# A change to a kernel

A Trainium2 kernel in raw Bass. Each change is traced through the code before it is run; then its result is given, and at the end why.

## The inputs

From the reference program:

~~~python
D_MODEL = 1024
BATCH = 1
SEQ = 2048
DEPTH = 1
D_MIX = D_MODEL
ATTN_WIDTH = D_MIX // 2
SSM_WIDTH = D_MIX - ATTN_WIDTH
QK_NOPE_DIM = 128
QK_ROPE_DIM = 64
V_HEAD_DIM = 128
N_ATTN_HEADS = ATTN_WIDTH // V_HEAD_DIM
Q_RANK = D_MODEL // 4
KV_RANK = D_MODEL // 8
ROPE_THETA = 10000.0
Q_BLOCK = 128
SSM_GROUP_CH = 16
SSM_GROUPS = SSM_WIDTH // SSM_GROUP_CH
SSM_STATE = 64
DT_MIN = 1e-3
DT_MAX = 1e-1
EPS = 1e-6
SPLITS = (Q_RANK, KV_RANK, QK_ROPE_DIM, ATTN_WIDTH, SSM_WIDTH, SSM_WIDTH)
D_IN = sum(SPLITS)
CTX_LEN = 256
GRID_W = 64
HEAD_DIM = 64
ATTN_HEADS = 8
ATTN_KV_HEADS = 2
GQA_GROUP = ATTN_HEADS // ATTN_KV_HEADS
RET_HEADS = 4
RET_QK_DIM = 64
RET_V_DIM = 128
ATTN_WIDTH_2 = ATTN_HEADS * HEAD_DIM
RET_WIDTH = RET_HEADS * RET_V_DIM
MIX_WIDTH = ATTN_WIDTH_2 + RET_WIDTH
PROJ_SIZES = (ATTN_WIDTH_2, ATTN_KV_HEADS * HEAD_DIM, ATTN_KV_HEADS * HEAD_DIM,
              RET_HEADS * RET_QK_DIM, RET_HEADS * RET_QK_DIM, RET_WIDTH, RET_WIDTH)
N_GROUPS = 4
def setup_inputs(seed=0):
    out = dict(first_inputs(seed))
    for name, value in second_inputs(seed + 1).items():
        if name != "x":
            out[name + "_2"] = value
    return out
def setup_inputs(seed=0):
    import zlib
    import numpy as np
    out = dict(_drawn_inputs(seed))
    spreads = {}
    factors = {'s5_lam_re': 64.0,
     'b_glu': 8.0,
     'ctx_2': 4.735,
     'c_ctx_2': 4.066,
     'b_ada_2': 6.044,
     'norm1_g_2': 5.173,
     'attn_q_norm_2': 8.0,
     'attn_k_norm_2': 8.0,
     'ret_gn_g_2': 8.0,
     'ret_gn_b_2': 8.0,
     'norm2_g_2': 4.031,
     'moe_b_grp_2': 8.0,
     'moe_b_exp_2': 27.973}
    for name, (base, spread) in spreads.items():
        noise = np.random.default_rng([zlib.crc32(name.encode()), seed]).standard_normal(out[name].shape)
        drawn = base * np.exp(spread * noise) if base else spread * noise
        out[name] = jnp.asarray(drawn.astype(out[name].dtype))
    for name, factor in factors.items():
        out[name] = (out[name] * factor).astype(out[name].dtype)
    return out
~~~

## The kernel

This version passes the check below. Parts that the changes do not touch are left out, as marked.

~~~python
import math
from contextlib import ExitStack
import numpy as np
import concourse.bass as bass
from concourse import mybir
F32 = mybir.dt.float32
I32 = mybir.dt.int32
F32R = mybir.dt.float32r
ALU = mybir.AluOpType
ACT = mybir.ActivationFunctionType
AX_X = mybir.AxisListType.X
ds = bass.ds
P = 128
BANK = 512
DM = 1024
KC = DM // P
SEQ = 2048
NT = SEQ // P
EPS = 1e-6
QR, KVR, RD = 256, 128, 64
H1, DN, DV = 4, 128, 128
# ... lines 22 to 34 left out
def bcast(ap, shape):
    return ap.to_broadcast(shape)
class Tile:
    def __init__(self, i, b, n):
        self.i, self.b, self.n, self.first = i, b, n, isinstance(i, int) and i == 0
    def before(self):
        return Tile(self.i - 1, 1 - self.b, self.n if self.b else self.n - 1)
    def tokens(self):
        return ds(self.i * P, P)
def tile_at(i):
    return Tile(i, i % 2, i // 2)
def tiles(eng, n, body, last=1, up=None):
    body(tile_at(0))
    if up:
        up()
    turns = (n - 1 - last) // 2
    assert 1 + 2 * turns + last == n
    with eng.Fori(0, turns) as j:
        body(Tile(2 * j + 1, 1, j))
        body(Tile(2 * j + 2, 0, j + 1))
    for i in range(n - last, n):
        body(tile_at(i))
# ... lines 57 to 66 left out
class Kit:
    def __init__(self, nc, ctx, stage, spent):
        self.nc, self.ctx, self.stage, self.sems = nc, ctx, stage, []
        self.spent, self.cleared = spent, []
        ctx.callback(self.release)
    def clear_spent(self, pool):
        while self.spent:
            pool.sem_clear(self.spent[0])
            self.cleared.append(self.spent.pop(0))
    def release(self):
        for sem in self.cleared:
            self.nc.release_semaphore(sem)
        self.spent.extend(self.sems)
    def sb(self, name, shape, dt=F32):
        return self.ctx.enter_context(self.nc.sbuf_tensor(f"{self.stage}_{name}", shape, dt))
    def ps(self, name, shape=(P, BANK), dt=F32):
        return self.ctx.enter_context(self.nc.psum_tensor(f"{self.stage}_{name}", list(shape), dt))
    def sem(self, name):
        self.sems.append(self.nc.alloc_semaphore(f"{self.stage}_{name}"))
        return self.sems[-1]
# ... lines 87 to 144 left out
        pA, pB, pC, pD, pE, pF = (k.ps(f"p{n}") for n in "ABCDEF")
# ... lines 146 to 150 left out
        S = {n: k.sem(n) for n in names}
        x_loaded, stored_1, stored_2 = ([k.sem(f"{n}{b}") for b in range(2)] for n in ("x_loaded", "stored_1_", "stored_2_"))
        w_cols = [(0, ZC)] + [(ZC + n * AW, ZC + (n + 1) * AW) for n in range(3)]
        w_loaded = [k.sem(f"w_loaded{n}") for n in range(4)]
        block = ctx.enter_context(nc.Block())
# ... lines 156 to 162 left out
        def _(pool):
            k.clear_spent(pool)
        @block.sync
        def _(sp):
            def wait(sem, value):
                sp.wait_ge(sem, value)
                sp.sem_inc(S["sp_turn"], 1)
# ... lines 170 to 601 left out
            rope_copies(tile_at(NT - 1))
# ... lines 603 to 609 stand in the diff
        nk = key_tiles * P
        groups = [(g, min(4, key_tiles - 4 * g)) for g in range((key_tiles + 3) // 4)]
# ... lines 612 to 614 left out
        KH = [k.sb(f"KH{n}", [P, nk], F32R) for n in range(len(key_sets))]
        KL = [k.sb(f"KL{n}", [P, nk], F32R) for n in range(len(key_sets))]
        V = k.sb("V", [P, key_tiles, out.shape[1] if nope else KA])
# ... lines 618 to 620 left out
        QH, QL = ([k.sb(f"{n}{b}", [P, heads, P], F32R) for b in range(2)] if nope else None for n in ("QH", "QL"))
        PR = [k.sb(f"PR{b}", [P, nk]) for b in range(2)]
        PT = k.sb("PT", [P, key_tiles, P])
        OB = [k.sb(f"OB{b}", [P, heads * dv]) for b in range(2)]
        top, bias, total, inverse = ([k.sb(f"{n}{b}", [P, 1]) for b in range(2)] for n in ("top", "bias", "total", "inverse"))
        sums = [k.sb(f"sums{b}", [P, banks]) for b in range(2)]
# ... lines 627 to 638 stand in the diff
        v_loaded = [k.sem(f"v_loaded{n}") for n in range(len(value_loads))]
        stored = [k.sem(f"stored{b}") for b in range(2)]
        block = ctx.enter_context(nc.Block())
        def unit(t, h):
            return t.i * heads + h
        def before(t, h):
            return (t, h - 1) if h else (t.before(), heads - 1)
        def new_sets(h):
            return range(sets_of_head(h - 1) if h else 0, sets_of_head(h))
        @block.sync
        def _(sp):
            wait = waiting_sp(sp, S["sp_turn"])
# ... lines 651 to 656 stand in the diff
                    if n >= 2:
                        sp.wait_ge(S["k_split"], n - 1)
                        sp.wait_ge(S["k_split_dve"], n - 1)
                    for rows, src in key_sets[n]:
                        sp.dma_start(KX[n % 2][rows, :], src).then_inc(k_loaded[n], 16)
                for dst, src in value_loads[v_done:parts_of_head(h)]:
                    sp.dma_start(dst, src).then_inc(v_loaded[v_done], 16)
# ... lines 664 to 675 stand in the diff
            def store(t):
                wait(S["o_ready"], (t.i + 1) * heads)
                sp.dma_start(out[t.tokens(), :], OB[t.b][:]).then_inc(stored[t.b], 16)
            tiles(sp, NT, tile, last=3)
# ... lines 680 to 684 left out
        def _(pool):
# ... lines 686 to 692 left out
                pool.tensor_tensor(QP[t.b][RD:P], RQ[RD:P, 0], QT[RD:P, 0], ALU.subtract).then_inc(S["q_split"], 1)
            def low_keys(h):
                for n in new_sets(h):
                    pool.wait_ge(S["k_high"], n + 1)
                    pool.tensor_tensor(KL[n][:, pool_keys], KX[n % 2][:, pool_keys], KT[:, pool_keys], ALU.subtract).then_inc(S["k_split"], 1)
            k.clear_spent(pool)
            low_queries(tile_at(0))
            pool.wait_ge(S["q_split"], 1)
# ... lines 701 to 709 stand in the diff
                u = unit(t, h)
                m = groups[g][1]
                if g == 0 and h == 0:
                    pe.wait_ge(S["q_split"], t.i + 1)
                if g == 0 and t.first:
                    pe.wait_ge(S["k_split"], sets_of_head(h))
                    pe.wait_ge(S["k_split_dve"], sets_of_head(h))
# ... lines 717 to 723 left out
                for n, (q, keys) in enumerate(products):
                    mm = pe.matmul(pS[:, g, 0:m * P], q[:, h, :], keys[:, g * BANK:g * BANK + m * P],
# ... lines 726 to 741 left out
            def apply(t, h, g):
# ... lines 743 to 749 left out
                for j in range(groups[g][1]):
                    jj = 4 * g + j
                    mm = pe.matmul(pO[:, 0:dv], PT[:, jj, :], values(V, h, jj), start=jj == 0, stop=jj == key_tiles - 1)
# ... lines 753 to 757 left out
            def of_unit_before(steps, t, h):
                pt, ph = before(t, h)
                for what, g in steps:
                    if what is turn:
# ... lines 762 to 774 stand in the diff
        def _(act):
            def move(t, h):
                u = unit(t, h)
                for g in act_moves:
                    m = groups[g][1]
                    act.wait_ge(S["t_ps"], u * banks + g + 1)
                    act.activation(PT[:, 4 * g:4 * g + m, :].rearrange("p a b -> p (a b)"), pT[g % 2][:, 0:m * P], ACT.Copy).then_inc(S["act_moved"], 1)
            def exps(t, h, b):
# ... lines 783 to 786 left out
                for g, m in groups:
                    act.activation(PR[b][:, g * BANK:g * BANK + m * P], pS[:, g, 0:m * P], ACT.Exp, bias=bias[b][:], scale=scale,
                                   accum_out=sums[b][:, g:g + 1]).then_inc(S["p_ready"], 1)
            def tile(t):
                for h in range(heads):
# ... lines 792 to 797 stand in the diff
        def _(dve):
# ... lines 799 to 816 left out
                dve.tensor_reduce(total[b][:], sums[b][:], AX_X, ALU.add).then_inc(S["total_ready"], 1)
# ... lines 818 to 823 left out
                dve.tensor_scalar(OB[t.b][:, h * dv:(h + 1) * dv], pO[:, 0:dv], inverse[b][:], None, ALU.mult).then_inc(S["o_ready"], 1)
# ... lines 825 to 833 left out
            def high_keys(h):
                for n in new_sets(h):
                    dve.wait_ge(k_loaded[n], 16 * len(key_sets[n]))
# ... lines 837 to 839 left out
                    high_part(dve, KT[:], KX[n % 2][:]).then_inc(S["k_masked"], 1)
# ... lines 841 to 850 stand in the diff
                    for g in range(banks):
# ... lines 852 to 855 left out
                    if t.first and h + 1 < heads:
# ... lines 857 to 861 left out
            tiles(dve, NT, tile)
# ... lines 863 to 869 stand in the diff
        v = D["v"].rearrange("(n p) d -> p n d", p=P)
        return [(V[:, :, h * DV:(h + 1) * DV], v[:, :, h * DV:(h + 1) * DV]) for h in range(H1)]
    def load_query(sp, q, tok, sem):
        sp.dma_start(q[:, 1], D["qn"].rearrange("(h p) t -> p h t", p=P)[:, :, tok]).then_inc(sem, 16)
# ... lines 874 to 880 stand in the diff
    HD2 = 2 * HG
    with ExitStack() as ctx:
        k = Kit(nc, ctx, "s5", C["spent"])
        d_col = k.sb("d_col", [P, NG])
        RING = 3
        X = [k.sb(f"X{b}", [P, HG, NCH]) for b in range(RING)]
        TV, TU = ([k.sb(f"{n}{b}", [P, len(TABLES), HG, POWERS, GC]) for b in range(RING)] for n in ("TV", "TU"))
        skip = k.sb("skip", [GC, NG, GC])
        COS, SIN = ([k.sb(f"{n}{b}", [P, HD2, NCH]) for b in range(2)] for n in ("COS", "SIN"))
# ... lines 890 to 898 left out
        S = {n: k.sem(n) for n in names}
        x_loaded, t_loaded = ([k.sem(f"{n}{b}") for b in range(RING)] for n in ("x_loaded", "t_loaded"))
        c_loaded, L_dma, y_stored = ([k.sem(f"{n}{b}") for b in range(2)] for n in ("c_loaded", "L_dma", "y_stored"))
        block = ctx.enter_context(nc.Block())
# ... lines 903 to 1066 left out
        def _(dve):
# ... lines 1068 to 1088 left out
            shape = [GC, NG, GC]
            dve.tensor_tensor(skip[:], bcast(C["ident"][0:GC, 0:GC].unsqueeze(1), shape), bcast(d_col[0:GC, :].unsqueeze(2), shape), ALU.mult).then_inc(S["skip_ready"], 1)
            for h in range(TURNS):
                scan(h)
def waiting_sp(sp, turn):
    def wait(sem, value):
# ... lines 1095 to 1101 stand in the diff
        w_glu = k.sb("w_glu", [P, SM, SW])
        out_g, b_glu, half_b = k.sb("out_g", [P, KC]), k.sb("b_glu", [P, SM]), k.sb("half_b", [P, SM])
# ... lines 1104 to 1111 left out
        CH, CL = ([k.sb(f"{n}{b}", [P, KC, P], F32R) for b in range(2)] for n in ("CH", "CL"))
# ... lines 1113 to 1124 left out
        S = {n: k.sem(n) for n in names}
        loaded, x_loaded, stored, y_loaded = ([k.sem(f"{n}{b}") for b in range(2)] for n in ("loaded", "x_loaded", "stored", "y_loaded"))
        block = ctx.enter_context(nc.Block())
        flat = lambda t: t[:].rearrange("p a b -> p (a b)")
        @block.gpsimd
        def _(pool):
            k.clear_spent(pool)
        @block.sync
        def _(sp):
# ... lines 1134 to 1149 left out
            for dst, src in ((b_glu, "b_glu"), (out_g, "out_g")):
                sp.dma_start(dst[:], I[src]).then_inc(S["small_loaded"], 16)
# ... lines 1152 to 1155 left out
            load_x(tile_at(0))
# ... lines 1157 to 1162 stand in the diff
            def tile(t):
                if not t.first:
                    store(t.before())
                    if not (isinstance(t.i, int) and t.i == NT - 1):
                        nxt = Tile(t.i + 1, 1 - t.b, t.n + t.b)
                        load_x(nxt)
                if not (isinstance(t.i, int) and t.i >= NT - 2):
# ... lines 1170 to 1176 stand in the diff
        @block.vector
# ... lines 1178 to 1251 left out
                dve.tensor_tensor(CS[:], a[:], bcast(r2[:].unsqueeze(1), [P, SM, P]), ALU.mult).then_inc(S["cs_ready"], 1)
# ... lines 1253 to 1322 left out
        def _(pe):
# ... lines 1324 to 1346 left out
            def tile(t):
# ... lines 1348 to 1351 left out
                for m in range(SM):
                    for c in range(SM):
                        mm = pe.matmul(pG[:, m * P:(m + 1) * P], w_glu[:, c, m * P:(m + 1) * P], v[:, c, :], start=c == 0, stop=c == SM - 1)
# ... lines 1355 to 1358 left out
                for c in range(SM):
                    mm = pe.matmul(pN[:, 0:P], C["ones"][:], sq[:, c, :], start=c == 0, stop=c == SM - 1)
                mm.then_inc(S["norm_ps"], 1)
# ... lines 1362 to 1364 left out
                for c in range(SM):
                    tr = pe.transpose(pTr[:, c * P:(c + 1) * P], tha[:, c, :], C["ident"][:])
# ... lines 1367 to 1453 stand in the diff
NC2 = CTX // P
RW = HR * RV
# ... lines 1456 to 1465 stand in the diff
        HF = k.sb("HF", [P, KC, P])
        HH, HL = ([k.sb(f"{n}{b}", [P, KC, P], F32R) for b in range(2)] for n in ("HH", "HL"))
        NH = HA + HKV
        Z = k.sb("Z", [P, NH + 2 * HR, HD])
        ZR = k.sb("ZR", [P, NH + 2 * HR, HD])
# ... lines 1471 to 1476 left out
        TA = k.sb("TA", [P, 5, P])
        TR = k.sb("TR", [P, 4, P])
        ssq, std, rstd = ([k.sb(f"{n}{b}", [P, 1]) for b in range(2)] for n in ("ssq", "std", "rstd"))
        pT = [k.ps(f"pT{b}") for b in range(2)]
        pZ = [k.ps(f"pZ{b}") for b in range(5)]
        pR = k.ps("pR")
        names = """weights_loaded turn ssq_done std_ready rstd_ready h_ready hT_ps hT_ready z_ps zq_moved zk_moved zr_moved v_moved g_moved
# ... lines 1484 to 1490 stand in the diff
        def tiles2(eng, body):
            tiles(eng, NT, body)
            for i in range(NT, NTT):
                body(tile_at(i))
        def is_last(t):
            return isinstance(t.i, int) and t.i == NTT - 1
# ... lines 1497 to 1501 left out
        def _(pool):
            k.clear_spent(pool)
        @block.sync
        def _(sp):
            wait = waiting_sp(sp, S["turn"])
            sp.sem_inc(S["v_stored"], 16 * V_STORES)
            sp.sem_inc(S["t_stored"], 16 * T_STORES)
            def load_x(i, b, ctx_tile=False):
                src = I["ctx"][(i - NT) * P:(i - NT + 1) * P, :] if ctx_tile else D["x1"][ds(i * P, P), :]
                sp.dma_start(X[b][:], src).then_inc(x_loaded[b], 16)
            load_x(0, 0)
            load_x(1, 1)
# ... lines 1514 to 1521 stand in the diff
                wait(S["v_moved"], t.i + 1)
                wait(S["zk_moved"], t.i + 1)
                sp.dma_start(D["va"][tok, :], VA[:]).then_inc(S["v_stored"], 16)
                sp.dma_start(D["vr"].rearrange("(h p) x -> p h x", p=P)[:, :, ds(t.i * RV, RV)], VR[:].rearrange("p (h d) -> p h d", d=RV)).then_inc(S["v_stored"], 16)
                sp.dma_start(D["gr"].rearrange("(h p) x -> p h x", p=P)[:, :, ds(t.i * RV, RV)], GR[:].rearrange("p (h d) -> p h d", d=RV)).then_inc(S["v_stored"], 16)
                wait(S["kr_moved"], t.i + 1)
# ... lines 1528 to 1533 left out
            def tile(t):
                if not (isinstance(t.i, int) and t.i >= NTT - 2):
                    wait(S["hT_ps"], 2 * t.i + 2)
                    load_x(t.i + 2, t.b, isinstance(t.i, int) and t.i + 2 >= NT)
                if not t.first:
                    store(t.before())
# ... lines 1540 to 1546 left out
        def _(pe):
            def turned(t):
                i = t.i
                pe.wait_ge(S["roped"], i + 1)
                for n in range(3):
# ... lines 1552 to 1555 left out
                    for m in range(*cols):
                        at = (m - cols[0]) * P
                        tr = pe.transpose(bank[:, at:at + P], ZR[:, 2 * m:2 * m + 2, :].rearrange("p h d -> p (h d)"), C["ident"][:])
                    tr.then_inc(S["tr_ps"], 1)
            def transposed(t):
# ... lines 1561 to 1564 left out
                for c in range(KC):
                    tr = pe.transpose(pT[c // 4][:, (c % 4) * P:(c % 4 + 1) * P], X[b][:, c * P:(c + 1) * P], C["ident"][:])
                    if c % 4 == 3:
                        tr.then_inc(S["hT_ps"], 1)
            def tile(t):
                i, b = t.i, t.b
                pe.wait_ge(S["hT_ready"], i + 1)
                for n, (lo, hi) in enumerate(BANKS2):
                    if t.first:
                        pe.wait_ge(S["w_split"], n + 1)
                    else:
                        pe.wait_ge(S[("zq_moved", "zk_moved", "zr_moved", "v_moved", "g_moved")[n]], i)
# ... lines 1577 to 1583 stand in the diff
                        mm = pe.matmul(pZ[n][:, 0:hi - lo], HL[b][:, c, :], WH[:, c, lo:hi], start=False, stop=c == KC - 1)
                    mm.then_inc(S["z_ps"], 1)
# ... lines 1586 to 1593 left out
        def _(act):
# ... lines 1595 to 1627 left out
            def heads(t):
                act.wait_ge(S["hss_done"], t.i + 1)
                act.activation(hsd[:], hss[:], ACT.Sqrt, bias=C["eps"][:], scale=1 / HD).then_inc(S["hsd_ready"], 1)
            def moves(t):
                for n in range(3):
                    act.wait_ge(S["tr_ps"], 3 * t.i + n + 1)
                    dst = (TA[:, 0:4, :], TA[:, 4:5, :], TR[:])[n]
# ... lines 1635 to 1637 left out
                    act.activation(dst.rearrange("p a b -> p (a b)"), (pR, pT[0], pT[1])[n][:, 0:width], ACT.Copy).then_inc(S["tr_moved"], 1)
            act.sem_inc(S["tr_moved"], 1)
            square_sum(tile_at(0))
# ... lines 1641 to 1647 stand in the diff
        @block.vector
        def _(dve):
# ... lines 1650 to 1656 left out
            def low(t):
# ... lines 1658 to 1679 left out
            def norm_rope(t):
# ... lines 1681 to 1701 left out
                else:
                    shape = [P, all_h, half]
# ... lines 1704 to 1710 left out
                    dve.tensor_tensor(out[:, :, :, 0], out[:, :, :, 0], t1[:], ALU.subtract)
# ... lines 1712 to 1715 left out
            normalise(tile_at(0))
# ... lines 1717 to 1723 stand in the diff
    KT2 = NT + NC2
# ... lines 1725 to 1730 left out
    GROUPS = [(h, lo, min(lo + 2 * BANK, NK)) for h in range(G4) for lo in range(0, NK, 2 * BANK)]
    NG2 = len(GROUPS)
    TURNS = NG2 + 1
    scale = HD ** -0.5
    with ExitStack() as ctx:
        k = Kit(nc, ctx, "a2", C["spent"])
        KX = [k.sb(f"KX{g}", [P, NK]) for g in range(HKV)]
        KH = [k.sb(f"KH{g}", [P, NK], F32R) for g in range(HKV)]
# ... lines 1739 to 1754 left out
        S = {n: k.sem(n) for n in names}
# ... lines 1756 to 1758 left out
        block = ctx.enter_context(nc.Block())
# ... lines 1760 to 1787 left out
        def _(pool):
            for b in range(2):
                pool.memset(QA2[b][0:HD].bitcast(F32), 0.0).then_inc(S["q_zeros"], 1)
            pool.memset(zeros[:], 0.0).then_inc(S["zeros_ready"], 1)
            for g in range(HKV):
                pool.memset(KL[g][0:HD, :].bitcast(F32), 0.0).then_inc(S["k_zeros"], 1)
            pool.wait_ge(S["k_zeros"], HKV)
            for g in range(HKV):
                pool.memset(KL[g][0:1, :].bitcast(F32), 1.0).then_inc(S["k_rows"], 1)
            pool.memset(V1[:, :, :, HD:2 * HD], 1.0).then_inc(S["v_ones"], 1)
            k.clear_spent(pool)
# ... lines 1799 to 1899 left out
                dve.tensor_tensor(QA1[b][HD:P], RQ[b][HD:P], QA2[b][HD:P].bitcast(F32), ALU.subtract).then_inc(S["q_split"], 1)
# ... lines 1901 to 1924 left out
                dve.tensor_tensor(OT[i % 2][:, g * G4:(g + 1) * G4, :].rearrange("p h t -> p (h t)"), o[0:HD, :], REC[:], ALU.mult).then_inc(S["o_ready"], 1)
# ... lines 1926 to 1964 left out
        W = [k.sb(f"W{b}", [P, KC, BANK]) for b in range(2)]
# ... lines 1966 to 1973 left out
        S = {n: k.sem(n) for n in names}
        kv_loaded, qk_loaded, w_loaded, stored = ([k.sem(f"{n}{b}") for b in range(2)] for n in ("kv_loaded", "qk_loaded", "w_loaded", "stored"))
        block = ctx.enter_context(nc.Block())
        w_view = I["w_ada"].rearrange("(k p) n -> p k n", p=P)
# ... lines 1978 to 1982 left out
        def _(pool):
            k.clear_spent(pool)
# ... lines 1985 to 2098 left out
            dve.tensor_copy(alone[:], bcast(M["cs"][:, :, 0:1], [P, KC, P])).then_inc(S["alone_ready"], 1)
# ... lines 2100 to 2258 left out
        WH, WL = (k.sb(n, [P, KC, DM], F32R) for n in ("WH", "WL"))
# ... lines 2260 to 2265 left out
        shift, scale = k.sb("shift", [P, DM]), k.sb("scale", [P, DM])
# ... lines 2267 to 2273 left out
        S = {n: k.sem(n) for n in names}
        loaded, a_loaded, x_loaded, stored = ([k.sem(f"{n}{b}") for b in range(2)] for n in ("loaded", "a_loaded", "x_loaded", "stored"))
        w_loaded = [k.sem(f"w_loaded{h}") for h in range(2)]
        block = ctx.enter_context(nc.Block())
# ... lines 2278 to 2282 left out
        def _(pool):
            k.clear_spent(pool)
# ... lines 2285 to 2318 left out
            def tile(t):
                if not (isinstance(t.i, int) and t.i >= NT - 2):
                    wait(S["ct_ps"], t.i + 1)
                    load(Tile(t.i + 2, t.b, t.n + 1))
                if not t.first:
                    store(t.before())
                    if not (isinstance(t.i, int) and t.i == NT - 1):
                        load_x(Tile(t.i + 1, 1 - t.b, t.n + t.b))
                if not (isinstance(t.i, int) and t.i >= NT - 2):
                    wait(S["a_split"], t.i + 1)
                    load_attention(Tile(t.i + 2, t.b, t.n + 1))
# ... lines 2330 to 2403 left out
            def tile(t):
                i, b = t.i, t.b
                if not t.first:
                    modulate(t.before())
                if not is_last(t):
                    branches_moved(after(t))
                act.wait_ge(S["x2_ready"], i + 1)
                act.activation(junk[:], X2[b][:], ACT.Square, accum_out=ssq[:]).then_inc(S["ssq_done"], 1)
                act.wait_ge(S["ssq_done"], i + 1)
                act.activation(std[:], ssq[:], ACT.Sqrt, bias=C["eps"][:], scale=1 / DM).then_inc(S["std_ready"], 1)
# ... lines 2414 to 2437 left out
                    dve.tensor_tensor(WL[:, c, cols], w_out[:, c, cols], WH[:, c, cols].bitcast(F32), ALU.subtract).then_inc(S["w_split"], 1)
# ... lines 2439 to 2471 left out
        g1 = [k.sb(f"g1{n}", [P, NT, NGRP]) for n in range(3)]
# ... lines 2473 to 2476 left out
        within, before, place = (k.sb(n, [P, NT, NE]) for n in ("within", "before", "place"))
        rev4, rev8, blocks_c, upper, token, rows = (M["constants"][n] for n in DISPATCH_CONSTANTS)
        mult = k.sb("mult", [P, NE, NT])
        cnt, nblk, last, start = (k.sb(n, [P, NE]) for n in "cnt nblk last start".split())
# ... lines 2481 to 2487 left out
        pw, pt, ps = k.ps("pw"), k.ps("pt"), k.ps("ps")
        names = "loaded exp1_in exp1 exp2_in exp2 step chosen ranks first_known w_loaded tokens_in rows_in listed".split()
        S = {n: k.sem(n) for n in names}
        block = ctx.enter_context(nc.Block())
        @block.gpsimd
        def _(pool):
            k.clear_spent(pool)
        @block.sync
        def _(sp):
            sp.dma_start(mult[:], I["mult"]).then_inc(S["loaded"], 16)
            sp.wait_ge(S["first_known"], 1)
            first = sp.value_load(M["block_expert"][0:1, 0:1], min_val=0, max_val=NE - 1)
            for n in ("gate", "up"):
                src = I["moe_w_" + n].rearrange("e (p k) n -> p e (k n)", p=P)
                sp.dma_start(M["W"][n][0][:].unsqueeze(1), src[:, ds(first, 1), :]).then_inc(S["w_loaded"], 16)
            sp.wait_ge(S["w_loaded"], 32)
        @block.scalar
        def _(act):
            act.wait_ge(S["exp1_in"], 1)
            act.activation(g1[0][:], g1[0][:], ACT.Exp).then_inc(S["exp1"], 1)
            act.wait_ge(S["exp2_in"], 1)
            act.activation(s1["r"][:], s1["r"][:], ACT.Exp).then_inc(S["exp2"], 1)
        @block.tensor
        def _(pe):
            pe.wait_ge(M["constants_loaded"], 16 * len(DISPATCH_CONSTANTS))
            pe.wait_ge(S["chosen"], 1)
            m = MM[:].rearrange("p t e -> p (t e)")
            pe.matmul(pw[:], upper[:], m, start=True, stop=True)
            pe.matmul(pt[:], C["ones"][:], m, start=True, stop=True).then_inc(S["ranks"], 1)
            pe.wait_ge(S["tokens_in"], 1)
            for q in range(4):
                pe.wait_ge(S["rows_in"], q + 1)
                for j in range(8 * q, 8 * q + 8):
                    mm = pe.matmul(ps[:, 0:NBT], in_row[:, j, :], in_block[:, j, :], start=j == 0, stop=j == 2 * NT - 1)
            mm.then_inc(S["listed"], 1)
# ... lines 2523 to 2572 left out
            do(dve.tensor_tensor_scan(last[:], C["ones"][:, 0:NE], nblk[:], 0.0, ALU.mult, ALU.add))
# ... lines 2574 to 2610 left out
        W = M["W"]
        WH = {n: k.sb(f"{n}_high", [P, KC * DE], F32R) for n in kinds}
        WL = {n: k.sb(f"{n}_low", [P, KC * DE], F32R) for n in kinds}
        XG = [k.sb(f"XG{b}", [P, DM]) for b in range(2)]
        XH, XL = ([k.sb(f"{n}{b}", [P, KC, P], F32R) for b in range(2)] for n in ("XH", "XL"))
        TH, HH = k.sb("TH", [P, DE]), k.sb("HH", [P, KD, P])
# ... lines 2617 to 2622 left out
        S = {n: k.sem(n) for n in names}
        w_high, w_low = ({n: k.sem(f"{what}_{n}") for n in kinds} for what in ("w_high", "w_low"))
        w_loaded = {n: [k.sem(f"w_loaded_{n}{b}") for b in range(len(W[n]))] for n in kinds}
        x_loaded, stored = ([k.sem(f"{n}{b}") for b in range(2)] for n in ("x_loaded", "stored"))
        block = ctx.enter_context(nc.Block())
# ... lines 2628 to 2655 left out
            def tile(t):
                i = t.i
                load("down", t, None if t.first else i)
                load("up", after(t), None if t.first else i)
                if not t.first:
                    store(t.before())
                load("gate", Tile(i + 2, t.b, t.n + 1), i + 2)
# ... lines 2663 to 2679 left out
        def _(pool):
            for i in range(NB + 1):
                if i == 2:
                    k.clear_spent(pool)
                if i >= 2:
                    pool.wait_ge(S["t_ps"], i - 1)
                pool.indirect_dma_start(out=XG[i % 2][:], out_offset=None, in_=D["h"],
                                        in_offset=bass.IndirectOffsetOnAxis(ap=M["slots"][:, i:i + 1], axis=0)).then_inc(x_loaded[i % 2], 16)
# ... lines 2688 to 2875 left out
        S = {n: k.sem(n) for n in names}
        y1_loaded, y2_loaded, x_loaded, stored = ([k.sem(f"{n}{b}") for b in range(DEEP)] for n in ("y1_loaded", "y2_loaded", "x_loaded", "stored"))
        block = ctx.enter_context(nc.Block())
# ... lines 2879 to 2898 left out
        def _(pool):
            for i in range(NT):
                b = i % DEEP
                if i >= DEEP:
                    pool.wait_ge(S["sum_ready"], i - DEEP + 1)
                pool.indirect_dma_start(out=Y2[b][:], out_offset=None, in_=D["yb"],
                                        in_offset=bass.IndirectOffsetOnAxis(ap=M["dest"][:, 1, i:i + 1], axis=0)).then_inc(y2_loaded[b], 16)
                if i >= DEEP:
                    pool.wait_ge(stored[b], 16 * (i // DEEP))
                pool.indirect_dma_start(out=Y1[b][:], out_offset=None, in_=D["yb"],
                                        in_offset=bass.IndirectOffsetOnAxis(ap=M["dest"][:, 0, i:i + 1], axis=0)).then_inc(y1_loaded[b], 16)
        @block.scalar
        def _(act):
            def norm(i):
                act.wait_ge(S["x3_ready"], i + 1)
                act.activation(junk[:], X2[i % DEEP][:], ACT.Square, accum_out=ssq[:, i:i + 1]).then_inc(S["ssq_done"], 1)
                act.wait_ge(S["ssq_done"], i + 1)
                act.activation(std[:, i:i + 1], ssq[:, i:i + 1], ACT.Sqrt, bias=C["eps"][:], scale=1 / DM).then_inc(S["std_ready"], 1)
            for i in range(NT):
                b = i % DEEP
                act.wait_ge(y1_loaded[b], 16 * (i // DEEP + 1))
                act.activation(Y1[b][:], Y1[b][:], ACT.Copy, scale=M["weights"][:, 0, i:i + 1]).then_inc(S["y1_ready"], 1)
                if i:
                    norm(i - 1)
            norm(NT - 1)
# ... lines 2924 to 2945 left out
def block_pair_kernel(nc, I, out):
    D = {}
    for name, rows, cols in (
        ("qn", H1 * DN, SEQ), ("kn", H1 * DN, SEQ), ("qr", H1 * RD, SEQ), ("kr", P, SEQ), ("v", SEQ, AW), ("ga", SEQ, AW),
        ("gs", SW, SEQ), ("u", SW, SEQ), ("y", SW, SEQ), ("ao", SEQ, AW), ("x1", SEQ, DM), ("gates", P, NROWS * DM),
        ("va", SEQ + CTX, KA), ("vr", HR * P, (NT + NC2) * RV), ("gr", HR * P, (NT + NC2) * RV), ("krt", HR * P, (NT + NC2) * HD),
        ("qka", QA + KA, SEQ + CTX), ("qkr", 2 * RQ, SEQ + CTX), ("ao2", QA, SEQ), ("ret", HR * P, NT * RV), ("x2", SEQ, DM),
        ("h", SEQ, DM), ("yb", NB * P, DM), ("tv", NT * P, GB * POWERS * GC), ("tu", NT * P, GB * POWERS * GC),
        ("w_in_2", DM, PROJ), ("w_out", DM, DM), ("cos", NT * P, HG * NCH), ("sin", NT * P, HG * NCH),
    ):
        D[name] = nc.dram_tensor("between_" + name, [rows, cols], F32, kind="Internal").ap()
    with ExitStack() as ctx:
        spent = []
        k = Kit(nc, ctx, "all", spent)
        C = {"spent": spent, "ident": k.sb("ident", [P, P]), "ones": k.sb("ones", [P, P]), "eps": k.sb("eps", [P, 1]),
             "one": k.sb("one", [P, 1]), "half_pi": k.sb("half_pi", [P, 1]), "mag8": k.sb("mag8", [P, NDG]), "half_sign": k.sb("half_sign", [P, 1])}
        M = {"mod": k.sb("mod", [P, 2 * KC, 2]), "cs": k.sb("cs", [P, KC, 2])}
        loaded = k.sem("loaded")
        with nc.Block() as block:
            @block.sync
            def _(sp):
                sp.dma_start(C["ident"][:], I["ident"]).then_inc(loaded, 16)
                sp.dma_start(C["half_sign"][:], I["half_sign"]).then_inc(loaded, 16)
                sp.wait_ge(loaded, 32)
            @block.vector
            def _(dve):
                dve.memset(C["ones"][:], 1.0)
                dve.memset(C["eps"][:], EPS)
# ... lines 2974 to 2984 stand in the diff
        M["weights"] = k.sb("weights", [P, 2, NT])
# ... lines 2986 to 3002 left out
            def _(pool):
                k.clear_spent(pool)
                pool.sem_clear(loaded)
                pool.sem_clear(M["constants_loaded"])
# ... lines 3007 to 3009 left out
    def rows(a):
        return c(a.reshape(-1, P).T)
# ... lines 3012 to 3079 left out
~~~

## The check

Each version is built for the chip and then run in the instruction-level simulator with its race detector on. The run must end, and the outputs must be finite and agree with the reference within bounds. A version can fail by a data race, a semaphore race, a deadlock, NaN or inf, wrong values, a read of memory that it has not written, or a refusal by the build. The simulator fills memory that was never written with NaN and refuses most reads of bytes that still belong to an earlier tile. The race detector takes semaphore waits and drains, with what follows from them, as order. Queue order serves between TensorE's matmuls and transposes, except in the row-tile case below; on another engine it does not order a compute instruction's write after an earlier compute instruction's read, whatever the distance. It also counts as data races, when nothing orders them, two engines on one PSUM bank and 32-partition quadrant, reads included; two matmuls from different row tiles of one tiling mode into one bank and quadrant; and two Pool instructions in which different Q7 cores both read or both write the same 16 partitions, the cores being counted from each operand's start partition. A wait on an engine's compute instruction covers its earlier compute instructions. Most reads of SBUF or PSUM bytes last written under another tensor's name are refused, padding included.

## Change 1, to the kernel above

~~~diff
--- before.py
+++ after.py
@@ -603,7 +603,9 @@
 HIGH_BITS = -4096
 def high_part(dve, out, x):
     return dve.tensor_scalar(out.bitcast(I32), x.bitcast(I32), HIGH_BITS, None, ALU.bitwise_and)
-def attention(nc, C, stage, copied, heads, dv, key_tiles, scale, nope, key_sets, sets_of_head, value_parts, parts_of_head, load_query,
+NMOD = 6
+NROWS = 4
+def attention(nc, I, C, M, stage, copied, heads, dv, key_tiles, scale, nope, key_sets, sets_of_head, value_parts, parts_of_head, load_query,
               query_dmas, values, out):
     with ExitStack() as ctx:
         k = Kit(nc, ctx, stage, C["spent"])
@@ -627,12 +629,20 @@
         pS = k.ps("pS", (P, banks, BANK))
         pT = [k.ps(f"pT{b}") for b in range(2)]
         pO = k.ps("pO")
+        PIECES = 2 * KC
+        cs, mod = M["cs"], M["mod"]
+        cc, half_c = (k.sb(n, [P, KC, 2]) for n in ("cc", "half_c"))
+        b_col, g1 = k.sb("b_col", [P, NMOD * KC]), k.sb("g1", [P, KC])
+        ada_w = k.sb("ada_w", [P, KC, P])
+        ada_t = k.sb("ada_t", [P, 2, KC, P])
+        pC = k.ps("pC")
         act_moves, dve_moves = [2, 3], [g for g in range(banks) if g not in (2, 3)]
         pool_keys = slice(0, nk * 3 // 8)
         dve_keys = slice(nk * 3 // 8, nk)
         maxima = [k.sb(f"maxima{b}", [P, banks]) for b in range(2)]
         names = """q_loaded q_masked q_high q_low k_masked q_split k_high k_split k_split_dve s_ps maxima_ready top_ready bias_ready p_ready t_ps act_moved dve_moved
-            o_ps total_ready inverse_ready o_ready sp_turn copied""".split()
+            o_ps total_ready inverse_ready o_ready sp_turn copied
+            c_loaded tanh_done silu cs_ready ada_loaded ada_multiplied ada_halved ada_summed ada_ps ada_moved gains""".split()
         S = {n: k.sem(n) for n in names}
         k_loaded = [k.sem(f"k_loaded{n}") for n in range(len(key_sets))]
         value_loads = value_parts(V)
@@ -651,6 +661,8 @@
             for b in range(2):
                 sp.sem_inc(stored[b], 16)
             load_query(sp, RQ, ds(0, P), S["q_loaded"])
+            for dst, name in ((cc, "c2"), (b_col, "b_ada_col"), (g1, "g1")):
+                sp.dma_start(dst[:], I[name]).then_inc(S["c_loaded"], 16)
             v_done = 0
             for h in range(heads):
                 for n in new_sets(h):
@@ -664,12 +676,19 @@
                     v_done += 1
             sp.wait_ge(S["q_split"], 1)
             load_query(sp, RQ, ds(P, P), S["q_loaded"])
+            def load_piece(p):
+                src = I["w_ada"].rearrange("(k p) n -> p k n", p=P)[:, :, ds(p * P, P)]
+                sp.dma_start(ada_w[:], src).then_inc(S["ada_loaded"], 16)
+            load_piece(0)
             def tile(t):
                 if not (isinstance(t.i, int) and t.i >= NT - 2):
                     wait(S["q_split"], t.i + 2)
                     load_query(sp, RQ, ds((t.i + 2) * P, P), S["q_loaded"])
                 if not t.first:
                     store(t.before())
+                if not (isinstance(t.i, int) and t.i == NT - 1):
+                    wait(S["ada_multiplied"], t.i + 1)
+                    load_piece(t.i + 1)
                 for dst, src, rows in copied:
                     part = ds(t.i * rows, rows)
                     sp.dma_start(dst[part, :], src[part, :]).then_inc(S["copied"], 16)
@@ -701,9 +720,27 @@
             for h in range(heads):
                 low_keys(h)
             pool.wait_ge(S["k_split"], len(key_sets))
+            def modulation(t):
+                i = t.i
+                if t.first:
+                    pool.wait_ge(S["cs_ready"], 1)
+                else:
+                    pool.wait_ge(S["ada_ps"], i)
+                pool.wait_ge(S["ada_loaded"], 16 * i + 16)
+                shape = [P, 2, KC, P]
+                pool.tensor_tensor(ada_t[:], bcast(ada_w[:].unsqueeze(1), shape), bcast(cs[:].rearrange("p k v -> p v k").unsqueeze(3), shape),
+                                   ALU.mult).then_inc(S["ada_multiplied"], 1)
+                pool.wait_ge(S["ada_multiplied"], i + 1)
+                for n, half in enumerate((KC // 2, KC // 4)):
+                    low, high = ada_t[:, :, 0:half, :], ada_t[:, :, half:2 * half, :]
+                    pool.tensor_tensor(low, low, high, ALU.add).then_inc(S["ada_halved"], 1)
+                    pool.wait_ge(S["ada_halved"], 2 * i + n + 1)
+                pool.tensor_tensor(ada_t[:, :, 0, :], ada_t[:, :, 0, :], ada_t[:, :, 1, :], ALU.add).then_inc(S["ada_summed"], 1)
             def tile(t):
                 low_queries(Tile(t.i + 1, 1 - t.b, t.n + t.b))
+                modulation(t)
             tiles(pool, NT - 1, tile, last=2)
+            modulation(tile_at(NT - 1))
         @block.tensor
         def _(pe):
             def scores(t, h, g):
@@ -762,13 +799,23 @@
                         turn(pt, ph, (h - 1) % 2, g)
                     else:
                         apply(pt, ph, g)
+            def modulation(t):
+                pe.wait_ge(S["ada_summed"], t.i + 1)
+                if not t.first:
+                    pe.wait_ge(S["ada_moved"], t.i)
+                for v in range(2):
+                    mm = pe.matmul(pC[:, v:v + 1], ada_t[:, v, 0, :], C["ones"][:, 0:1], start=True, stop=True)
+                mm.then_inc(S["ada_ps"], 1)
             def tile(t):
                 for h in range(heads):
                     for g in range(banks):
                         scores(t, h, g)
                         if not (t.first and h == 0):
                             of_unit_before(between[g], t, h)
+                    if h == 1 and not t.first:
+                        modulation(t.before())
             tiles(pe, NT, tile)
+            modulation(tile_at(NT - 1))
             for steps in between:
                 of_unit_before(steps, tile_at(NT), 0)
         @block.scalar
@@ -792,6 +839,8 @@
                     if not (t.first and h == 0):
                         move(*before(t, h))
                     exps(t, h, h % 2)
+            act.wait_ge(S["c_loaded"], 48)
+            act.activation(half_c[:], cc[:], ACT.Tanh, scale=0.5).then_inc(S["tanh_done"], 1)
             tiles(act, NT, tile)
             move(tile_at(NT - 1), heads - 1)
         @block.vector
@@ -841,10 +890,20 @@
                     dve.wait_ge(S["k_masked"], n + 1)
                     dve.tensor_copy(KH[n][:], KT[:]).then_inc(S["k_high"], 1)
                     dve.tensor_tensor(KL[n][:, dve_keys], KX[n % 2][:, dve_keys], KT[:, dve_keys], ALU.subtract).then_inc(S["k_split_dve"], 1)
+            def modulation(t):
+                dve.wait_ge(S["ada_ps"], t.i + 1)
+                dve.tensor_copy(mod[:, ds(t.i, 1), :], pC[:, 0:2].unsqueeze(1)).then_inc(S["ada_moved"], 1)
             high_queries(tile_at(0))
             high_keys(0)
+            dve.wait_ge(S["c_loaded"], 48)
+            dve.wait_ge(S["tanh_done"], 1)
+            dve.scalar_tensor_tensor(cs[:], half_c[:], 1.0, cc[:], ALU.add, ALU.mult).then_inc(S["silu"], 1)
+            dve.wait_ge(S["silu"], 1)
+            dve.tensor_scalar(cs[:], cs[:], 0.5, None, ALU.mult).then_inc(S["cs_ready"], 1)
             def tile(t):
                 for h in range(heads):
+                    if h == 3 and not t.first:
+                        modulation(t.before())
                     if h == 2 and not (isinstance(t.i, int) and t.i == NT - 1):
                         high_queries(Tile(t.i + 1, 1 - t.b, t.n + t.b))
                     any_before = not (t.first and h == 0)
@@ -863,7 +922,15 @@
             for g in dve_moves:
                 move(tile_at(NT - 1), heads - 1, g)
             finish(tile_at(NT - 1), heads - 1, 1)
-def attention_1(nc, I, C, D):
+            modulation(tile_at(NT - 1))
+            dve.wait_ge(S["ada_moved"], PIECES)
+            dve.tensor_tensor(mod[:], mod[:], bcast(b_col[:, 0:PIECES].unsqueeze(2), [P, PIECES, 2]), ALU.add).then_inc(S["gains"], 1)
+            scale_rows = mod[:, KC:2 * KC, :]
+            dve.wait_ge(S["gains"], 1)
+            dve.tensor_scalar(scale_rows, scale_rows, 1.0, None, ALU.add).then_inc(S["gains"], 1)
+            dve.wait_ge(S["gains"], 2)
+            dve.tensor_tensor(scale_rows, scale_rows, bcast(g1[:].unsqueeze(2), [P, KC, 2]), ALU.mult).then_inc(S["gains"], 1)
+def attention_1(nc, I, C, D, M):
     every = slice(0, P)
     key_sets = [[(every, D["kr"])]] + [[(every, D["kn"][h * P:(h + 1) * P, :])] for h in range(H1)]
     def value_parts(V):
@@ -874,7 +941,7 @@
         for half in range(2):
             sp.dma_start(q[half * RD:(half + 1) * RD, 0], D["qr"].rearrange("(h p) t -> p h t", p=RD)[:, :, tok]).then_inc(sem, 16)
     copied = [(D[n], I[n], DM // NT) for n in ("w_in_2", "w_out")]
-    attention(nc, C, "a1", copied, H1, DV, NT, (DN + RD) ** -0.5, 1, key_sets, lambda h: h + 2, value_parts, lambda h: h + 1, load_query, 3,
+    attention(nc, I, C, M, "a1", copied, H1, DV, NT, (DN + RD) ** -0.5, 1, key_sets, lambda h: h + 2, value_parts, lambda h: h + 1, load_query, 3,
               lambda V, h, j: V[:, j, h * DV:(h + 1) * DV], D["ao"])
 def s5(nc, I, D, C):
     TURNS = NG // HG
@@ -1095,7 +1162,7 @@
         sp.wait_ge(sem, value)
         sp.sem_inc(turn, 1)
     return wait
-def mix_1(nc, I, D, C):
+def mix_1(nc, I, D, C, M):
     with ExitStack() as ctx:
         k = Kit(nc, ctx, "m1", C["spent"])
         WH, WL = (k.sb(n, [P, KC, DM], F32R) for n in ("WH", "WL"))
@@ -1157,6 +1224,10 @@
             load_x(tile_at(1))
             sp.dma_start(post_g[:], I["post_g"]).then_inc(S["post_loaded"], 16)
             sp.dma_start(WL[:].bitcast(F32), D["w_out"].rearrange("(k p) n -> p k n", p=P)).then_inc(S["out_loaded"], 16)
+            def load_projection(n):
+                lo, hi = BANKS2[n]
+                src = D["w_in_2"].rearrange("(k p) n -> p k n", p=P)[:, :, lo:hi]
+                sp.dma_start(M["w_in_2"][:, :, lo:hi].bitcast(F32), src).then_inc(M["w_in_2_loaded"][n], 16)
             def store(t):
                 wait(S["x1_ready"], t.i + 1)
                 sp.dma_start(D["x1"][t.tokens(), :], X1[t.b][:]).then_inc(stored[t.b], 16)
@@ -1170,7 +1241,11 @@
                     wait(S["cs_ready"], t.i + 1)
                     wait(S["av_ready"], t.i + 1)
                     load(Tile(t.i + 2, t.b, t.n + 1))
-            tiles(sp, NT, tile, last=3)
+            tile(tile_at(0))
+            for i in range(1, NT):
+                tile(tile_at(i))
+                if 4 <= i < 4 + EARLY:
+                    load_projection(i - 4)
             store(tile_at(NT - 1))
             for b in range(2):
                 sp.wait_ge(stored[b], 16 + 16 * (NT // 2))
@@ -1367,87 +1442,6 @@
                 tr.then_inc(S["at_ps"], 1)
             tiles(pe, NT, tile)
             last_stage(tile_at(NT - 1))
-NMOD = 6
-NROWS = 4
-def modulations(nc, I, D, C, M):
-    with ExitStack() as ctx:
-        k = Kit(nc, ctx, "ada", C["spent"])
-        PIECES = 4
-        W = [k.sb(f"W{p}", [P, KC, BANK]) for p in range(PIECES)]
-        cc, half = (k.sb(n, [P, KC, 2]) for n in ("cc", "half"))
-        cs = M["cs"]
-        both = k.sb("both", [P, KC, 2, P // 2])
-        R = [k.sb(f"R{b}", [P, BANK]) for b in range(2)]
-        b_col, g1 = k.sb("b_col", [P, NMOD * KC]), k.sb("g1", [P, KC])
-        pc = [k.ps(f"pc{b}") for b in range(2)]
-        pr = [k.ps(f"pr{b}") for b in range(2)]
-        names = "loaded tanh_done silu cs_ready rows_ps row_moved cols_ps cols_moved gains".split()
-        S = {n: k.sem(n) for n in names}
-        w_loaded = [k.sem(f"w_loaded{p}") for p in range(PIECES)]
-        block = ctx.enter_context(nc.Block())
-        mod = M["mod"]
-        w_view = I["w_ada"].rearrange("(k p) n -> p k n", p=P)
-        @block.gpsimd
-        def _(pool):
-            k.clear_spent(pool)
-        @block.sync
-        def _(sp):
-            sp.dma_start(cc[:], I["c2"]).then_inc(S["loaded"], 16)
-            for p in range(PIECES):
-                sp.dma_start(W[p][:], w_view[:, :, p * BANK:(p + 1) * BANK]).then_inc(w_loaded[p], 16)
-                if p == 0:
-                    sp.dma_start(b_col[:], I["b_ada_col"]).then_inc(S["loaded"], 16)
-                    sp.dma_start(g1[:], I["g1"]).then_inc(S["loaded"], 16)
-        @block.scalar
-        def _(act):
-            act.wait_ge(S["loaded"], 48)
-            act.activation(half[:], cc[:], ACT.Tanh, scale=0.5).then_inc(S["tanh_done"], 1)
-            for p in range(PIECES):
-                act.wait_ge(S["rows_ps"], p + 1)
-                if p >= 2:
-                    act.wait_ge(S["cols_ps"], p - 1)
-                act.activation(R[p % 2][:], pr[p % 2][:], ACT.Copy).then_inc(S["row_moved"], 1)
-        @block.tensor
-        def _(pe):
-            pe.wait_ge(S["cs_ready"], 1)
-            def rows(p):
-                pe.wait_ge(w_loaded[p], 16)
-                if p >= 2:
-                    pe.wait_ge(S["row_moved"], p - 1)
-                for c in range(KC):
-                    mm = pe.matmul(pr[p % 2][:], both[:, c].rearrange("p x y -> p (x y)"), W[p][:, c, :], start=c == 0, stop=c == KC - 1)
-                mm.then_inc(S["rows_ps"], 1)
-            def columns(p):
-                pe.wait_ge(S["row_moved"], p + 1)
-                if p >= 2:
-                    pe.wait_ge(S["cols_moved"], p - 1)
-                for m in range(4):
-                    tr = pe.transpose(pc[p % 2][:, m * P:(m + 1) * P], R[p % 2][:, m * P:(m + 1) * P], C["ident"][:])
-                tr.then_inc(S["cols_ps"], 1)
-            rows(0)
-            for p in range(1, PIECES):
-                rows(p)
-                columns(p - 1)
-            columns(PIECES - 1)
-        @block.vector
-        def _(dve):
-            dve.wait_ge(S["loaded"], 48)
-            dve.wait_ge(S["tanh_done"], 1)
-            dve.scalar_tensor_tensor(cs[:], half[:], 1.0, cc[:], ALU.add, ALU.mult).then_inc(S["silu"], 1)
-            dve.wait_ge(S["silu"], 1)
-            dve.tensor_scalar(cs[:], cs[:], 0.5, None, ALU.mult).then_inc(S["silu"], 1)
-            dve.wait_ge(S["silu"], 2)
-            dve.tensor_copy(both[:], bcast(cs[:].unsqueeze(3), [P, KC, 2, P // 2])).then_inc(S["cs_ready"], 1)
-            for p in range(PIECES):
-                dve.wait_ge(S["cols_ps"], p + 1)
-                bias = bcast(b_col[:, 4 * p:4 * p + 4].unsqueeze(2), [P, 4, 2])
-                columns = pc[p % 2][:].rearrange("p (m x y) -> p m x y", m=4, x=2)[:, :, :, 0]
-                dve.tensor_tensor(mod[:, 4 * p:4 * p + 4, :], columns, bias, ALU.add).then_inc(S["cols_moved"], 1)
-            dve.wait_ge(S["cols_moved"], PIECES)
-            scale = mod[:, KC:2 * KC, :]
-            dve.tensor_scalar(scale, scale, 1.0, None, ALU.add).then_inc(S["gains"], 1)
-            dve.wait_ge(S["gains"], 1)
-            dve.tensor_tensor(scale, scale, bcast(g1[:].unsqueeze(2), [P, KC, 2]), ALU.mult).then_inc(S["gains"], 1)
 HA, HKV, HD = 8, 2, 64
 HR, RV = 4, 128
 CTX = 256
@@ -1456,10 +1450,11 @@
 QA, KA, RQ = HA * HD, HKV * HD, HR * HD
 PROJ = QA + 2 * KA + 2 * RQ + 2 * RW
 BANKS2 = ((0, 512), (512, 1024), (1024, 1280), (1280, 1792), (1792, 2304))
+EARLY = 1
 def project_2(nc, I, D, C, M):
     with ExitStack() as ctx:
         k = Kit(nc, ctx, "p2", C["spent"])
-        WH, WL = (k.sb(n, [P, KC, PROJ], F32R) for n in ("WH", "WL"))
+        WH, WL = k.sb("WH", [P, KC, PROJ], F32R), k.sb("WL", [P, KC, PROJ - BANKS2[EARLY][0]], F32R)
         gq, gk = k.sb("gq", [P, HD]), k.sb("gk", [P, HD])
         cos, sin = k.sb("cos", [P, NT, HD // 2]), k.sb("sin", [P, NT, HD // 2])
         X = [k.sb(f"X{b}", [P, DM]) for b in range(2)]
@@ -1484,7 +1479,12 @@
             hss_done hsd_ready hr_ready zn_ready roped tr_ps tr_moved sq_ready rope_1 kr_moved w_high w_split hT_full hT_low v_stored t_stored""".split()
         S = {n: k.sem(n) for n in names}
         x_loaded = [k.sem(f"x_loaded{b}") for b in range(2)]
-        w_loaded = [k.sem(f"w_loaded{n}") for n in range(5)]
+        w_loaded = M["w_in_2_loaded"] + [k.sem(f"w_loaded{n}") for n in range(EARLY, len(BANKS2))]
+        def low_part(n):
+            lo, hi = BANKS2[n]
+            if n < EARLY:
+                return M["w_in_2"][:, :, lo:hi]
+            return WL[:, :, lo - BANKS2[EARLY][0]:hi - BANKS2[EARLY][0]]
         block = ctx.enter_context(nc.Block())
         NTT = NT + NC2
         V_STORES, T_STORES = 3, 4
@@ -1514,8 +1514,9 @@
             for dst, src in ((gq, "gq"), (gk, "gk"), (cos, "cos2"), (sin, "sin2")):
                 sp.dma_start(dst[:], I[src]).then_inc(S["weights_loaded"], 16)
             w_view = D["w_in_2"].rearrange("(k p) n -> p k n", p=P)
-            for n, (lo, hi) in enumerate(BANKS2):
-                sp.dma_start(WL[:, :, lo:hi].bitcast(F32), w_view[:, :, lo:hi]).then_inc(w_loaded[n], 16)
+            for n in range(EARLY, len(BANKS2)):
+                lo, hi = BANKS2[n]
+                sp.dma_start(low_part(n).bitcast(F32), w_view[:, :, lo:hi]).then_inc(w_loaded[n], 16)
             def store(t):
                 tok = t.tokens()
                 wait(S["g_moved"], t.i + 1)
@@ -1577,7 +1578,7 @@
                     for c in range(KC):
                         pe.matmul(pZ[n][:, 0:hi - lo], HH[b][:, c, :], WH[:, c, lo:hi], start=c == 0, stop=False)
                     for c in range(KC):
-                        pe.matmul(pZ[n][:, 0:hi - lo], HH[b][:, c, :], WL[:, c, lo:hi], start=False, stop=False)
+                        pe.matmul(pZ[n][:, 0:hi - lo], HH[b][:, c, :], low_part(n)[:, c, :], start=False, stop=False)
                     if n == 0:
                         pe.wait_ge(S["hT_low"], i + 1)
                     for c in range(KC):
@@ -1641,7 +1642,7 @@
             modulate(tile_at(0))
             for n, (lo, hi) in enumerate(BANKS2):
                 act.wait_ge(w_loaded[n], 16)
-                act.activation(WH[:, :, lo:hi], WL[:, :, lo:hi].bitcast(F32), ACT.Copy).then_inc(S["w_high"], 1)
+                act.activation(WH[:, :, lo:hi], low_part(n).bitcast(F32), ACT.Copy).then_inc(S["w_high"], 1)
             tiles2(act, tile)
             heads(tile_at(NTT - 1))
             moves(tile_at(NTT - 1))
@@ -1717,7 +1718,7 @@
             low(tile_at(0))
             for n, (lo, hi) in enumerate(BANKS2):
                 dve.wait_ge(S["w_high"], n + 1)
-                dve.tensor_tensor(WL[:, :, lo:hi], WL[:, :, lo:hi].bitcast(F32), WH[:, :, lo:hi].bitcast(F32), ALU.subtract).then_inc(S["w_split"], 1)
+                dve.tensor_tensor(low_part(n), low_part(n).bitcast(F32), WH[:, :, lo:hi].bitcast(F32), ALU.subtract).then_inc(S["w_split"], 1)
             tiles2(dve, tile)
             norm_rope(tile_at(NTT - 1))
 def attention_2(nc, C, D):
@@ -2974,11 +2975,14 @@
                 dve.memset(C["one"][:], 1.0)
                 dve.memset(C["half_pi"][:], math.pi / 2)
         project_1(nc, I, D, C)
-        attention_1(nc, I, C, D)
+        attention_1(nc, I, C, D, M)
         s5(nc, I, D, C)
-        mix_1(nc, I, D, C)
-        modulations(nc, I, D, C, M)
-        project_2(nc, I, D, C, M)
+        with ExitStack() as projection:
+            early = Kit(nc, projection, "p2w", spent)
+            M["w_in_2"] = early.sb("w_in_2", [P, KC, BANKS2[EARLY - 1][1]], F32R)
+            M["w_in_2_loaded"] = [early.sem(f"loaded{n}") for n in range(EARLY)]
+            mix_1(nc, I, D, C, M)
+            project_2(nc, I, D, C, M)
         attention_2(nc, C, D)
         retention(nc, I, D, C, M)
         M["logits"] = k.sb("logits", [P, NT, NL])
~~~

### Trace

1. The hunks in order.
- `NMOD`, `NROWS` move up; `attention` gains `I`, `M`.
- New SBUF tensors `cc`, `half_c`, `b_col`, `g1`, `ada_w` [P,8,128], `ada_t` [P,2,8,128]; new PSUM tensor `pC`; eleven new semaphores.
- SP: three loads on `c_loaded`; `load_piece` fills `ada_w`, one piece per tile.
- Pool: `modulation` multiplies and folds `ada_t`.
- PE: two matmuls into `pC[:, v:v+1]`.
- ACT: one Tanh before the tile loop.
- DVE: silu into `cs`, a copy into `mod[:, ds(t.i, 1), :]`, a tail of bias and gain.
- `mix_1`: SP loop unrolled; `load_projection(0)` after tile 4 into `M["w_in_2"]`.
- The `modulations` stage is removed.
- `project_2`: `WL` narrowed to 1792 columns; `low_part(n)` replaces `WL[:, :, lo:hi]`.
- Top level: Kit `early` spans `mix_1` and `project_2`.

2. PSUM banks in attention. `key_tiles` = NT = 16, so `groups` has 4 entries, and `act_moves` names groups 2 and 3. The line setting `banks` is left out; with one bank per group it is 4. Then `pS` 4 + `pT` 2 + `pO` 1 + `pC` 1 = 8 banks, exactly the eight of a partition. `pC` has a bank to itself.

3. SBUF in attention, bytes per partition. There are 5 key sets: `KH` + `KL` = 10 × 8192 = 81920. `KX` (2) and `KT` at [P, nk] give 24576. `V` is 16 × 512 × 4 = 32768, `PR` 16384, `PT` 8192, `OB` 4096, `QH`/`QL` 8192. That is 176128. `RQ` and `QT` are indexed [:, 0] and [:, 1] over 4 heads, about 4096 each, and `QP` about 4096: near 188400. New: `ada_w` 4096, `ada_t` 8192, small tensors about 350, giving near 201100; the constants in `C` and `M` add about 1500. That is roughly 10 KiB under the limit of about 208 KiB. Some declarations are left out, so the sum is an estimate.

4. SBUF in `mix_1` and `project_2`. `project_2` held 2 × 73728; now 73728 + 57344 + 16384, the same total. `mix_1` grows by 16384; its larger printed tensors (`WH`, `WL` 65536, `w_glu` 8192, `CH`/`CL` 16384) come to 90112, and most of the rest is left out, so no total can be formed.

5. `ada_w`: can piece i+1 overwrite it under the read of piece i? SP runs `wait(S["ada_multiplied"], t.i + 1)` before `load_piece(t.i + 1)`; the multiply that reads `ada_w` carries that increment. Tile 0 waits 1 and loads piece 1; tile 7 waits 8, loads piece 8; tile 14 loads piece 15; tile 15 skips. Only one DMA is in flight on `ada_loaded`, and Pool waits 16, 32, … 256. With `last=3`, turns = 6 and 1 + 12 + 3 = 16.

6. `ada_t` on Pool. Every instruction waits on the one before: `ada_multiplied` ≥ i+1, `ada_halved` ≥ 2i+1, then 2i+2 (i = 15: 31, 32). All operands start at partition 0 over 128 partitions, so each Q7 core keeps its own 16. The next multiply waits `ada_ps` ≥ i, the increment on the second matmul of piece i−1; the Trainium skill, TensorE page, states that matmuls complete in program order, so both stationary reads are covered. Folding 8 → 4 → 2 → 1 uses disjoint `low` and `high`. The operands are SBUF only, with at most three free dims. `tiles(pool, 15, last=2)` covers 0 to 14, and the extra call gives 15.

7. `pC`. Both matmuls have `start=True` in one bank. The Trainium skill, PSUM page, states that such a start clears the written-bits and leaves the data; nothing accumulates, so column 0 survives the second matmul. PE waits `ada_moved` ≥ i before piece i, so the DVE read of piece i−1 has ended; DVE waits `ada_ps` ≥ i+1. No two engines meet on that bank. The moving operand `C["ones"][:, 0:1]` is fp32 like `ada_t`, written by the opening memset.

8. Is there a cycle? PE takes piece i−1 in tile i after head 1, needing Pool's piece i−1 and DVE's move of piece i−2 (DVE tile i−1, head 3, which needs PE's tile i−1). Pool's piece i−1 follows `low_queries(i)`, needs `ada_ps` ≥ i−1 and the load issued in SP tile i−2. SP tile i−2 first waits `q_split` ≥ i, given by Pool before its piece i−1, and `o_ready` of tile i−3, finished in DVE tile i−2. Pool's `low_queries(i+1)` follows piece i−1 and needs DVE's `high_queries` at tile i, head 2; PE needs `q_split` ≥ i+2 only in tile i+1. Start: `cs_ready` comes from DVE before its tile loop, after a Tanh that needs only three early DMAs. `load_piece(0)` follows `q_split` ≥ 1 and the key loads, which depend on tile 0 work that waits on no piece. Each wait points backward.

9. The tails. PE runs piece 15 before the last `of_unit_before` steps; it needs `ada_moved` ≥ 15, from DVE tile 15 head 3, which needs `ada_ps` ≥ 15 from PE tile 15 head 1. Pool's piece 15 needs the load of SP tile 14, behind the store of tile 13. DVE's final move waits `ada_ps` ≥ 16, then `ada_moved` ≥ 16 orders all copies before the bias add, and `gains` 1, 2 chain the in-place updates.

10. Values. `ada_t[p, v, k, n]` = W[kP+p, iP+n] · cs[p, k, v]; folding k and summing p by the matmul yields out[n, v], column iP+n of the modulation. The removed stage put piece 4p+m at `mod[:, 4p+m, v]` with bias `b_col[:, 4p+m]`; the new code has the same index, 16 pieces. The silu formula and the (1 + scale) · `g1` tail are unchanged. The destination `mod[:, ds(t.i, 1), :]` is fp32 in SBUF, shape [P,1,2], matching its source; inside the loop its offset sits in a register, a form the printed lines show before only on DMAs.

11. Removed stage. Its semaphores were private; `mod` and `cs` are now written earlier and read stages later. Its `clear_spent` passes to `project_2`'s Pool, which clears `mix_1`'s semaphores; `early`'s semaphore enters `spent` only when `projection` exits.

12. `M["w_in_2"]`. The DMA reads `D["w_in_2"]`, copied during attention; `D["w_out"]` comes from the same `copied` list and is read in the same stage. The wait for `copied` lies in omitted lines. The load is waited in `project_2` by `act.wait_ge(w_loaded[0], 16)` with a single increment; DVE follows through `w_high`, PE through `w_split`. The buffer is allocated before `mix_1` opens, so no tensor of `mix_1` shares it, and the DMA writes all 512 columns under its own name. For n = 1 to 4, `low_part` spans 0:512, 512:768, 768:1280, 1280:1792. Unrolled `wait` values are plain integers.

13. Weighing. No fault is found in the printed lines. Remaining risks, in order of meeting: build refusal from space in attention or `mix_1`, or from the register-offset DVE write; then the DMA left unwaited across the `mix_1` boundary. The riskiest new access is the reuse of `ada_t` and `pC`, closed by `pool.wait_ge(S["ada_ps"], i)` and `pe.wait_ge(S["ada_moved"], t.i)`. The version is expected to pass.

Verdict before the run: it passes the check (chance of passing: 66 in 100).

### Result

The version failed with a data race.

~~~text
RaceCondition: Serialization hazard (Pool instruction with Q7 core 0 reading SBUF partitions 64-79 then Pool instruction with Q7 core 4 reading SBUF partitions 64-79): the earlier instruction is Pool instruction #14 and engine Pool is only synchronized with Pool instructions through #13 when the current instruction issues; two Q7 cores both reading, or both writing, the same 16 SBUF partitions at the same time can corrupt data and hang the Pool engine (seen on trn2 hardware). Make the Pool engine wait for the earlier instruction's completion before it issues the current one.
Earlier instruction:
I-3340 :  PL TensorTensor wait:S[a1_q_low]>=2 out=[dt.float32r@a1_QP1_set+32768:[[512, 64], [1, 512]]] in=[dt.float32@a1_RQ_set+65536:[[1024, 64], [1, 512]], dt.float32@a1_QT_set+65536:[[1024, 64], [1, 512]]] op=AluOpType.subtract  update:S[a1_q_split]++1
Current instruction:
I-3343 :  PL TensorTensor wait:S[a1_ada_loaded]>=16 out=[dt.float32@a1_ada_t_set:[[2048, 128], [1, 2048]]] in=[dt.float32@a1_ada_w_set:[[1024, 128], [0, 2], [1, 1024]], dt.float32@all_cs_set:[[16, 128], [1, 2], [2, 8], [0, 128]]] op=AluOpType.mult  update:S[a1_ada_multiplied]++1
~~~

## Trying a fix

The Pool instruction that issued second is the multiply I-3343 in `modulation`, over 128 partitions: Q7 core 4 reads 64-79. The earlier one, I-3340, is the subtract into `QP[t.b][RD:P]` that ends `low_queries`. It starts at partition 64, so core 0 reads 64-79. In tile 0 it raises `q_split` to 2, but the multiply waits only for `cs_ready` and `ada_loaded`, and the Pool engine is synchronized only through instruction #13. The change's `modulation(t)` directly after `low_queries(...)` set this off. Step 6 checked the cores only among the `ada_t` instructions. A repair must wait for `q_split` at t.i + 2 between the two calls. The reverse meeting, the `ada_summed` add followed by the next `low_queries`, has no printed wait, so it gets one too.

~~~diff
--- before.py
+++ after.py
@@ -737,6 +737,8 @@
                     pool.wait_ge(S["ada_halved"], 2 * i + n + 1)
                 pool.tensor_tensor(ada_t[:, :, 0, :], ada_t[:, :, 0, :], ada_t[:, :, 1, :], ALU.add).then_inc(S["ada_summed"], 1)
+                pool.wait_ge(S["ada_summed"], i + 1)
             def tile(t):
                 low_queries(Tile(t.i + 1, 1 - t.b, t.n + t.b))
+                pool.wait_ge(S["q_split"], t.i + 2)
                 modulation(t)
             tiles(pool, NT - 1, tile, last=2)
~~~

`low_queries` of tile t.i + 1 brings `q_split` to t.i + 2, so the first wait completes the 64-partition subtract before the multiply. The second wait finishes the fold before the next subtract. Both wait on increments Pool has already issued, so they add no cycle, and piece 15 follows a fold already waited for. No space is added. What remains is a fault the early stop hid, in `mix_1`, `project_2` or the register-offset write into `mod`. Chance of passing: 85 in 100.

The patched version passed the check.

The run confirms that the two waits together close the fault under the check; the patched version was not run on a chip. It cures the reported pair, since Pool completes the subtract before the multiply. The wait on `q_split` is not the only possible repair, although the try says "must": any wait before the multiply that covers the subtract's completion would order the pair. It gives up any overlap between the fold's tail or the subtract and the Pool instruction that follows. No run tested the `ada_summed` wait alone; left-out lines of `low_queries` may already supply that order.

## Why change 1 failed

The rule comes from the check: Q7 cores are counted from each operand's start partition, and two Pool instructions in which different cores both read or both write the same 16 partitions need order even without a shared tensor. Before the change, `pool.wait_ge(S["q_split"], 1)` and `pool.wait_ge(S["k_split"], len(key_sets))` fenced the printed changes of start partition. On trn2 such a meeting has been seen to corrupt data and hang the engine.

The trace in hindsight. Step 6 holds inside `modulation` only. It assumed that the new instructions neighbour only each other and never looked at what Pool issues just before the multiply or just after the last fold. The printed subtract on `RD:P`, with `RD` = 64, set beside the check's sentence on counting cores, was enough to find the pair.

"Every instruction waits on the one before" is also false: the multiply has no wait on the subtract, and `ada_ps` ≥ i implies only `q_split` ≥ i+1, one short of i+2. Step 8 noted the adjacency but tested only for cycles. Step 13 therefore named the wrong riskiest access. The loop counts of step 5 and the column ranges of step 12 hold.

To carry over. When a change inserts Pool instructions into an existing Pool stream, compare operand start partitions with those of the Pool instructions around them that no wait yet separates from them, loop wrap included, even where no tensor is shared. Where two reads, or two writes, start at different partitions and different cores thereby serve the same 16 partitions, look for a Pool wait that covers the earlier instruction's completion.
